# A change to a kernel

A Trainium2 kernel in raw Bass. Each change is traced through the code before it is run; then its result is given, and at the end why.

## The inputs

From the reference program:

~~~python
D_MODEL = 2048
BATCH = 1
SEQ = 256
DEPTH = 2
DEC_BATCH = 8
DEC_SEQ = 8
PAST_LEN = 256
PAGE_SIZE = 128
N_EVEN = (DEPTH + 1) // 2
N_ODD = DEPTH // 2
W_LRU = D_MODEL // 2
H_LRU = 16
BLK_LRU = W_LRU // H_LRU
CONV_LRU = 4
LRU_C = 8.0
H_ATT = 8
DV = (D_MODEL // 2) // H_ATT
DH = DV // 2
W_ATT = H_ATT * DV
W_IN_EVEN = 3 * W_ATT + 2 * W_LRU
W_OUT_EVEN = W_ATT + W_LRU
W_SC = D_MODEL
SC_CONV = 3
D_FF = 4 * D_MODEL
ROPE_THETA = 10000.0
RMS_EPS = 1e-6
Q_BLOCK = 128
NEG_INF = -1e30
kernel_name = "hybrid_rglru_diffattn_shortconv_decode_step"
~~~

The reference program's inputs, by name, type and shape:

~~~text
x_prompt: float32 [1, 256, 2048]
x_sample: float32 [8, 8, 2048]
cache_k: float32 [1, 20, 128, 8, 128]
cache_v: float32 [1, 20, 128, 8, 128]
state_lru_h: float32 [1, 8, 1024]
state_lru_conv: float32 [1, 8, 3, 1024]
state_sconv: float32 [1, 8, 2, 2048]
page_table: int32 [8, 2]
c_prompt: float32 [1, 2048]
c_sample: float32 [8, 2048]
norm_mix: float32 [2, 2048]
norm_mlp: float32 [2, 2048]
ada_mix_w: float32 [2, 2048, 6144]
ada_mix_b: float32 [2, 6144]
ada_mlp_w: float32 [2, 2048, 6144]
ada_mlp_b: float32 [2, 6144]
mlp_w1: float32 [2, 2048, 8192]
mlp_w2: float32 [2, 8192, 2048]
w_in_even: float32 [1, 2048, 5120]
w_out_even: float32 [1, 2048, 2048]
lru_conv_w: float32 [1, 4, 1024]
lru_conv_b: float32 [1, 1024]
lru_wa: float32 [1, 16, 64, 64]
lru_ba: float32 [1, 16, 64]
lru_wx: float32 [1, 16, 64, 64]
lru_bx: float32 [1, 16, 64]
lru_lam: float32 [1, 1024]
q_norm: float32 [1, 64]
k_norm: float32 [1, 64]
lambda_q1: float32 [1, 64]
lambda_k1: float32 [1, 64]
lambda_q2: float32 [1, 64]
lambda_k2: float32 [1, 64]
subln: float32 [1, 128]
w_in_odd: float32 [1, 2048, 6144]
sconv_w: float32 [1, 3, 2048]
w_out_odd: float32 [1, 2048, 2048]
~~~

## The kernel

This version passes the check below. Parts that the changes do not touch are left out, as marked.

~~~python
from contextlib import ExitStack, contextmanager
import numpy as np
import concourse.bass as bass
from concourse import mybir
F32 = mybir.dt.float32
F32R = mybir.dt.float32r
I32 = mybir.dt.int32
ALU = mybir.AluOpType
ACT = mybir.ActivationFunctionType
AX_X = mybir.AxisListType.X
P = 128
D = 2048
KT = D // P
SEQ, NB, DS = 256, 8, 8
TS = NB * DS
T = SEQ + TS
NC = 1 + NB
# ... lines 18 to 20 left out
FF = 8192
BLOCKS = FF // D
PAST, PAGE = 256, 128
PAGES = PAST // PAGE
SLOTS = 4
COLS = 256
GCOLS = 512
WIDE = 6
FIRST = 7
NARROW = 4
LATE = 7
# ... lines 32 to 44 left out
NVEC = _n
# ... lines 46 to 95 left out
        self.base, self.off = 0, 0
# ... lines 97 to 99 left out
    def up(self, n=1):
        self.off += n
        return self.now
@contextmanager
def looped(eng, lo, hi, per):
    if hi - lo == 1:
        yield lo
        return
    before = [(t, t.base, t.off) for t in per]
    with eng.Fori(lo, hi) as i:
        for t, base, off in before:
            t.base, t.off = base + i * per[t], off - lo * per[t]
        yield i
    for t, base, off in before:
        added = t.off - (off - lo * per[t])
        assert added == per[t], f"a turn adds {added}, not {per[t]}"
        t.base, t.off = base, off + (hi - lo) * per[t]
def trunk_kernel(nc, A, O):
    with ExitStack() as ctx:
# ... lines 119 to 125 left out
        def at(name, offset, shape, dt=F32):
            return nc.alloc_sbuf_tensor_at(name, shape, dt, offset=offset)
# ... lines 128 to 131 left out
        TILE = 4 * T
        xT = new("xT", [P, KT, T])
        RH = region(2 * KT * TILE)
        h_hi = at("h_hi", RH, [P, KT, T], F32R)
        h_lo = at("h_lo", RH + KT * TILE, [P, KT, T], F32R)
        RU = region(2 * KT * TILE)
        u_hi = at("u_hi", RU, [P, KT, T], F32R)
        u_lo = at("u_lo", RU + KT * TILE, [P, KT, T], F32R)
        raw = new("raw", [P, SLOTS, 4, COLS])
        RW = region(2 * 4 * SLOTS * 4 * COLS)
        w_hi = at("w_hi", RW, [P, SLOTS, 4, COLS], F32R)
        w_lo = at("w_lo", RW + 4 * SLOTS * 4 * COLS, [P, SLOTS, 4, COLS], F32R)
# ... lines 144 to 176 left out
        RM = region(14848)
        tmp4 = at("tmp4", RM + 4608, [P, 2, 4, T])
        mtmp = at("mtmp", RM + 4608, [P, 2, 2, T])
# ... lines 180 to 220 left out
        mm = ctx.enter_context(nc.psum_tensor("mm", [P, 3, 2, 512], F32))
        aux = ctx.enter_context(nc.psum_tensor("aux", [P, 2, 512], F32))
        acc = aux[:, 1, :]
        acc_gate = mm[:, 2, 1, :]
# ... lines 225 to 230 left out
        late_slot = [late_rows[:, n] for n in range(LATE - 2)] + [second_row, narrow_row]
        def C(name, rows=P):
# ... lines 233 to 250 left out
        hi_ready, lo_ready = sems("hi_ready lo_ready")
        chunk_used = sems("chunk_used")
        pair_free = sems("pair_free")
        relu_out = sems("relu_out")
# ... lines 255 to 257 left out
        late_in = [sem(f"late_in{s}") for s in range(LATE)]
        late_used = sem("late_used")
        narrow_in, second_in = sem("narrow_in"), sem("second_in")
# ... lines 261 to 275 left out
        u_val, u_hi_ready, u_ready = sems("u_val u_hi_ready u_ready")
# ... lines 277 to 292 left out
        st_rowT, st_row = sems("st_rowT st_row")
# ... lines 294 to 296 left out
        def slab(W, row, col):
            def at_chunk(s):
                return W[row + 512 * s:row + 512 * (s + 1), bass.ds(col, COLS)].rearrange("(k p) n -> p k n", p=P)
            return at_chunk
# ... lines 301 to 306 left out
        ADA = [A["ada_mix_w"][0], A["ada_mlp_w"][0], A["ada_mix_w"][1], A["ada_mlp_w"][1]]
        ADA_B = [ROW["ada_mix_b"], ROW["ada_mlp_b"], ROW["ada_mix_b"] + 48, ROW["ada_mlp_b"] + 48]
        GAIN = [ROW["norm_mix"], ROW["norm_mlp"], ROW["norm_mix"] + KT, ROW["norm_mlp"] + KT]
        MOD_READY = [8, 15, 21, 21]
        H_READY = [0, 10, 16, 22]
        UNITS = [(0, 1), (1, 1), (2, 2), (4, 4), (8, 4), (12, 4)]
        X_READY = [1, 9, 41, 49, 81]
# ... lines 314 to 319 stand in the diff
        @block.sync
        def _(sp):
            K, KW, KN = Tally(), Tally(), Tally()
            def load(src):
                slot = K.off % SLOTS
                if not (isinstance(K.now, int) and K.now < SLOTS):
                    sp.wait_ge(lo_ready, K.now - 3)
                sp.dma_start(raw[:, slot, :, :], src).then_inc(landed[slot], 16)
                K.up()
            def load_quad(src):
                for s in range(SLOTS):
                    load(src(s))
            def ada_first(n):
                slot = n % FIRST
                if n >= FIRST:
                    sp.wait_ge(first_used, n - (FIRST - 1))
                sp.dma_start(first_slot(n), ada_slab(ADA[0], n % 8, OPENING[n // 8] * GCOLS)
                             ).then_inc(first_in[slot], 16)
            def ada_wide(a, part, first=0, last=KT):
                for n in range(first, last):
                    slot = KW.now % WIDE
                    if KW.now >= WIDE:
                        sp.wait_ge(wide_used, KW.now - (WIDE - 1))
                    sp.dma_start(wide_slot[slot], ada_rows(ADA[a], P * n, part)).then_inc(wide_in[slot], 16)
                    KW.up()
            def part_rows(W1_sources, a, part, row):
                for n in range(4):
                    sp.wait_ge(narrow_used, KN.now - 1)
                    into, landed_in = ((narrow_row, narrow_in), (second_row, second_in))[n % 2]
                    sp.dma_start(into, ada_rows(ADA[a], row + P * n, part)).then_inc(landed_in, 16)
                    KN.up()
                    for src in W1_sources[2 * n - 2:2 * n + 2] if n % 2 else ():
                        load(src)
            def ada_narrow(a, g, tiles):
                if not (isinstance(KN.now, int) and KN.now == 0):
                    sp.wait_ge(narrow_used, KN.now)
                sp.dma_start(narrow[:, :, :], ada_burst(ADA[a], tiles[0], g * GCOLS)).then_inc(narrow_in, 16)
# ... lines 357 to 400 left out
            sp.wait_ge(first_used, 80 - 80 % FIRST)
# ... lines 402 to 409 left out
            sp.wait_ge(narrow_used, KN.now)
            ada_wide(1, 1, 1, 2)
            sp.wait_ge(chunk_used, 80)
# ... lines 413 to 417 left out
            def late_row(n):
                if n >= LATE:
                    sp.wait_ge(late_used, n - (LATE - 1))
                rows = ada_rows(ADA[2], P * n, 0) if n < KT else ada_rows(ADA[2], P * (n - KT + 2), 1)
                sp.dma_start(late_slot[n % LATE], rows).then_inc(late_in[n % LATE], 16)
            for c in range(8, 32):
                if c == 10:
                    sp.wait_ge(h_ready, 10)
                    sp.wait_ge(wide_used, KW.now)
                for n in LATE_ROWS.get(c, ()):
                    late_row(n)
                load(slab(A["w_out_even"][0], 0, c // 4 * COLS)(c % 4))
            def side_by_side(W, row, col, half, apart=COLS):
# ... lines 431 to 436 stand in the diff
                W1, W2 = mlp_weights(layer)
                with looped(sp, 0, KT // 4, {K: 8}) as j:
                    for half in range(2):
                        load_quad(side_by_side(W1, 0, b * D + j * (2 * COLS), half))
                with looped(sp, 0, KT // 2, {K: 4}) as j:
                    load_quad(inward(W2, b, j))
            def feed_with_ada(b, a, part, after, first=False):
                W1, W2 = mlp_weights(0)
                def turn(first, second, *where):
                    part_rows([f(s) for f in (first, second) for s in range(SLOTS)], *where)
                if first:
# ... lines 448 to 477 stand in the diff
            stores = [0]
            def store(dst, src):
                pool.dma_start(dst, src).then_inc(stored, 16)
                stores[0] += 1
            pool.dma_start(ptab[:, :], A["page_table"].rearrange("(o a) c -> o (a c)", o=1)).then_inc(tab_in, 16)
# ... lines 483 to 529 left out
            for k in range(4):
                cols = slice(512 * k, 512 * k + 512)
# ... lines 532 to 537 left out
        def _(act):
            K, G, U, AG, AF, AN = Tally(), Tally(), Tally(), Tally(), Tally(), Tally()
            N = [0]
            fn = nc.scalar.activation
            def split(n=4):
                for _ in range(n):
                    slot = K.off % SLOTS
                    act.wait_ge(landed[slot], (K.now - slot) * 4 + 16)
                    if not (isinstance(K.now, int) and K.now < SLOTS):
                        act.wait_ge(chunk_used, K.now - 3)
                    fn(w_hi[:, slot], raw[:, slot], ACT.Copy).then_inc(hi_ready, 1)
                    K.up()
            def multiplied(ahead=4):
                act.wait_ge(chunk_used, K.now - ahead)
# ... lines 552 to 630 left out
            def prompt(n, u):
                first, count = UNITS[u]
# ... lines 633 to 637 left out
            def high(n, u):
                first, count = UNITS[u]
# ... lines 640 to 654 left out
            def first_high(n):
                act.wait_ge(h_scaled, 6 * n + 1)
                fn(h_hi[:, 0, 0:SEQ], tmp4[:, 0, 0, 0:SEQ], ACT.Identity, bias=mod[:, n, 0, 0:1]).then_inc(h_prompt, 1)
                act.wait_ge(h_val, 6 * n + 1)
                fn(h_hi[:, 0, SEQ:T], tmp4[:, 0, 0, SEQ:T], ACT.Copy).then_inc(h_hi_ready, 1)
# ... lines 660 to 672 left out
                N[0] += 1
            def rounds(n):
                with looped(act, 0, n, {K: 4}):
                    split()
            def out_rows(k):
# ... lines 678 to 689 stand in the diff
                        hidden(0, i * 4, ahead=2)
                        split(3)
                        hidden(1, i * 4 + 2)
                    if ahead:
                        rounds(8)
# ... lines 695 to 701 stand in the diff
                else:
                    with looped(act, 0, 4, {K: 8, U: 2}) as i:
                        split(5)
                        hidden(0, i * 4, ahead=2)
                        split(3)
# ... lines 707 to 720 left out
            for p in range(4):
# ... lines 722 to 727 left out
                if p == 0:
                    logarithm()
                    act.dma_start(const[:, far], A["const"][:, far]).then_inc(in_far, 16)
# ... lines 731 to 762 left out
            for i in range(17):
# ... lines 764 to 775 left out
                if i != 8:
                    n = i if i < 8 else i - 1
                    tok, cols = (vtok, ktok)[n // 8], slice((n % 8) * P, (n % 8) * P + P)
# ... lines 779 to 875 left out
            fn(lrow[:, 0:512], mm[0:36, 2, 0, :], ACT.Copy)
            fn(lrow[:, 512:1024], aux[0:36, 0, :], ACT.Copy).then_inc(l_row, 1)
            rounds(5)
            split(2)
            norm()
# ... lines 881 to 894 stand in the diff
            for n in range(2):
                fn(srow_out[:, 512 * n:512 * n + 512], aux[0:18, n, :], ACT.Copy)
                last_copy = fn(srow_out[:, 1024 + 512 * n:1536 + 512 * n], mm[0:18, 2, n, :], ACT.Copy)
            last_copy.then_inc(st_row, 1)
            rounds(6)
# ... lines 900 to 904 left out
        def _(dve):
            K, G, U, steps = Tally(), Tally(), Tally(), Tally()
            G.off = 2
            N = [0]
# ... lines 909 to 912 left out
            def settle():
                dve.wait_ge(vec_steps, steps.now)
            def split(n=4):
                for _ in range(n):
                    slot = K.off % SLOTS
                    dve.wait_ge(hi_ready, K.now + 1)
                    v.tensor_tensor(w_lo[:, slot], raw[:, slot], w_hi[:, slot].bitcast(F32), ALU.subtract
                                    ).then_inc(lo_ready, 1)
                    K.up()
            def multiplied(ahead=4):
                dve.wait_ge(chunk_used, K.now - ahead)
# ... lines 924 to 957 left out
            AG, AT, X, R, SQ = Tally(), Tally(), Tally(), Tally(), Tally()
# ... lines 959 to 1215 left out
            def outward(n, squares=True, mid=None):
                per = {K: 8, G: 2, X: 2, steps: 2}
# ... lines 1218 to 1249 left out
            def out_rows(k):
                for tt, rows in ((0, P), (2, TS)):
                    dve.wait_ge(yt_t, 3 * k + tt + 1)
                    v.tensor_copy(ytok[0:rows, tt, 512 * k:512 * k + 512], out_bank(tt)[0:rows, :]).then_inc(y_rows, 1)
            def mlp(n, last, parts=False):
                def hidden(r, j):
                    R.up()
                    dve.wait_ge(relu_out, R.now)
                    v.tensor_tensor(mtmp[:, r], mtmp[:, r], mtmp[:, r], ALU.mult).then_inc(u_val, 1)
                    U.up()
# ... lines 1260 to 1271 stand in the diff
                        NU.up(4)
                    if ahead:
                        outward(n, squares, (lambda: ada_part(2, 2, acc_gate, narrow_used, NU.now)) if gate else None)
                    else:
                        for j in range(7):
                            if j in OUT_AFTER:
                                split(2)
                                out_rows(OUT_AFTER[j])
                                split(2)
                            else:
                                split()
                            residual(j % 2, 2 * j, n)
                        residual(1, 14, n, ahead=0)
# ... lines 1285 to 1296 stand in the diff
            NU = Tally()
            def project(r, j, ahead=4):
                multiplied(ahead)
                v.tensor_copy(pj[:, bass.ds(j, 2), :], mm[:, r, :, 0:T]).then_inc(pair_free, 1)
                G.up()
            def conv_and_gelu(i):
                gate = pj[:, bass.ds(i * 2 + 24, 2), :]
# ... lines 1304 to 1321 left out
                def gelu(n):
# ... lines 1323 to 1326 left out
                    elif n == 2:
                        v.tensor_tensor(g_tmp[:, :, :], g_tmp[:, :, :], gate, ALU.mult).then_inc(g_poly, 1)
# ... lines 1329 to 1452 left out
            def s_columns(b):
                now, before = 8 * (b % 4), 8 * ((b - 1) % 4)
# ... lines 1455 to 1481 left out
            def low(n, turn):
                first = 4 * n if n < 2 else 16 + 4 * n
                dve.wait_ge(y_hi, turn)
                v.tensor_tensor(h_lo[:, 4 * n:4 * n + 4, :], pj[:, first:first + 4, :],
                                h_hi[:, 4 * n:4 * n + 4, :].bitcast(F32), ALU.subtract).then_inc(h_ready, 1)
# ... lines 1487 to 1490 left out
            def samples_back():
                dve.wait_ge(s_back, 1)
                for n in range(4):
                    rows, cols = slice(4 * (n % 2), 4 * (n % 2) + 4), slice(SEQ + 32 * (n // 2), SEQ + 32 * (n // 2) + 32)
# ... lines 1495 to 1516 left out
            with looped(dve, 1, 3, {K: 8, G: 2, X: 2, SQ: 2, steps: 4}) as i:
# ... lines 1518 to 1520 left out
                residual(1, i * 4 + 2, 0, squares=True)
            ada_part(2, 0, acc, late_used, KT)
            last_pairs(0)
            norm()
            mlp(1, 0, True)
# ... lines 1526 to 1534 stand in the diff
                step(v.tensor_tensor(c_p[:, :, 2:2 + SEQ], mm[:, 1, :, 0:SEQ], mtmp[:, 0, :, 0:SEQ], ALU.mult))
                G.up(2)
                v.tensor_tensor(c_s[:, :, :, 2:2 + DS], mm[:, 1, :, SEQ:T].rearrange("p t (b q) -> p t b q", b=NB),
                                mtmp[:, 0, :, SEQ:T].rearrange("p t (b q) -> p t b q", b=NB), ALU.mult).then_inc(pair_free, 2)
                dve.wait_ge(pair_free, G.now)
                v.tensor_copy(stage[:, bass.ds(j * 2, 2), 0:2], c_p[:, :, SEQ:SEQ + 2])
                v.tensor_copy(stage[:, bass.ds(j * 2, 2), 2:18].rearrange("p t (b k) -> p t b k", k=2),
                              c_s[:, :, :, DS:DS + 2])
                dve.wait_ge(u_ready, U.now)
                for k in range(3):
                    if k:
                        settle()
                    for m in range(2):
                        w = vec[:, bass.ds(j * 2 + (ROW["sconv_w"] + k * KT + m), 1)]
                        out_p = mtmp[:, 1, m, 0:SEQ]
                        out_s = mtmp[:, 1, m, SEQ:T].rearrange("p (b q) -> p b q", b=NB)
                        if k == 0:
                            v.tensor_scalar(out_p, c_p[:, m, 0:SEQ], w, None, ALU.mult)
                            ins = v.tensor_scalar(out_s, c_s[:, m, :, 0:DS], w, None, ALU.mult)
                        else:
                            v.scalar_tensor_tensor(out_p, c_p[:, m, k:k + SEQ], w, out_p, ALU.mult, ALU.add)
# ... lines 1556 to 1562 stand in the diff
                U.up()
# ... lines 1564 to 1569 stand in the diff
            out_rows(3)
        @block.tensor
        def _(pe):
            K, G, R, F, KF, KW, KN = Tally(), Tally(), Tally(), Tally(), Tally(), Tally(), Tally()
            N = [0]
            def mul(out, lhsT, rhs, first, last):
                return nc.tensor.matmul(out, lhsT, rhs, start=first, stop=last)
            def pair(r, hi, lo, inputs=None, free=None, count=G, before=None, between=None):
                pe.wait_ge(*(free or (pair_free, G.now + 1)))
                for s in range(SLOTS):
                    slot = K.off % SLOTS
                    if before is not None:
                        before(s)
                    pe.wait_ge(lo_ready, K.now + 1)
                    for kk in range(4):
                        k = 4 * s + kk
                        if inputs is not None:
                            inputs(s, kk)
                        for m in range(2):
                            out, cols = mm[:, r, m, 0:T], slice(P * m, P * m + P)
                            mul(out, w_hi[:, slot, kk, cols], hi[:, k, :], k == 0, False)
                            mul(out, w_hi[:, slot, kk, cols], lo[:, k, :], False, False)
                            ins = mul(out, w_lo[:, slot, kk, cols], hi[:, k, :], False, k == KT - 1)
                    ins.then_inc(chunk_used, 1)
                    K.up()
                    if between is not None:
                        between(s)
                count.up()
            def last_pair(r, hi, lo):
                pe.wait_ge(pair_free, G.now + 1)
                for s in range(SLOTS):
                    slot = K.off % SLOTS
                    pe.wait_ge(lo_ready, K.now + 1)
                    for m, kk in ((m, kk) for m in range(2) for kk in range(4)) if s == 3 else (
                            (m, kk) for kk in range(4) for m in range(2)):
                        k = 4 * s + kk
                        out, cols = mm[:, r, m, 0:T], slice(P * m, P * m + P)
# ... lines 1607 to 1614 left out
            def both_pairs(hi, lo, free, inputs=None, count=G, before=None):
                def product(r, k, w, last=False):
                    for m in range(2):
                        out, cols = mm[:, r, m, 0:T], slice(P * m, P * m + P)
                        mul(out, w_hi[:, w, k % 4, cols], hi[:, k, :], k == 0, False)
                        mul(out, w_hi[:, w, k % 4, cols], lo[:, k, :], False, False)
                        ins = mul(out, w_lo[:, w, k % 4, cols], hi[:, k, :], False, k == KT - 1)
                    if last:
                        ins.then_inc(chunk_used, 1)
                done = 0
                if inputs:
                    done = 2
                    for n in range(2):
                        pe.wait_ge(*free[n])
                    if before is not None:
                        before(0)
                    pe.wait_ge(lo_ready, K.now + 2)
                    inputs(0, 0, True)
                    for part in range(2):
                        if part:
                            inputs(0, 0)
                        for r in range(2):
                            w = (K.off + r) % SLOTS
                            for m in range(2):
                                out, cols = mm[:, r, m, 0:T], slice(P * m, P * m + P)
# ... lines 1640 to 1649 left out
                for n in range(done, 2 * SLOTS):
                    r, s, slot = n % 2, n // 2, K.off % SLOTS
                    if n < 2:
                        pe.wait_ge(*free[n])
                    if before is not None:
                        before(n)
                    pe.wait_ge(lo_ready, K.now + 1)
                    for kk in range(4):
                        if inputs and r == 0:
                            inputs(s, kk)
# ... lines 1660 to 1665 stand in the diff
                    pair(1, hi, lo)
                    n -= 2
                if n:
                    with looped(pe, 0, n // 2, {K: 8, G: 2}):
                        pair(0, hi, lo)
# ... lines 1671 to 1674 left out
            def ada_first(count):
                for n in range(KF.now, KF.now + count):
                    slot, c = n % FIRST, n % 8
                    if c == 0 and n:
                        pe.wait_ge(ada_copied, F.now)
                    pe.wait_ge(first_in[slot], 16 * (n // FIRST + 1))
# ... lines 1681 to 1683 left out
            def part_tile(bank, k, row):
                cols = row.rearrange("p (t s i) -> p s t i", s=4, i=32)
                for n in range(4):
                    strip = slice(32 * n, 32 * n + 32)
                    ins = mul(bank[strip, :].rearrange("p (t i) -> p t i", i=32), cs[:, k, :], cols[:, n], k == 0, k == KT - 1)
                return ins
            def ada_wide():
                slot, k = KW.now % WIDE, KW.now % KT
                if k == 0:
                    pe.wait_ge(ada_turned, KW.now // KT + 1)
                pe.wait_ge(wide_in[slot], 16 * (KW.now // WIDE + 1))
                part_tile(acc, k, wide_slot[slot]).then_inc(wide_used, 1)
                KW.up()
            def ada_two(bank, k):
                for n in range(2):
                    pe.wait_ge((narrow_in, second_in)[n], 16 * (IN[n] + 1))
                    part_tile(bank, k + n, (narrow_row, second_row)[n]).then_inc(narrow_used, 1)
                    IN[n] += 1
            def ada_part(bank, k):
                pe.wait_ge(narrow_in, KN.now * 16 + 16)
                part_tile(bank, k, narrow_row).then_inc(narrow_used, 1)
                KN.up()
            def ada_narrow(tiles):
                if tiles[0] == 0 and not (isinstance(F.now, int) and F.now == 0):
                    pe.wait_ge(ada_copied, F.now)
                pe.wait_ge(narrow_in, KN.now * 16 + 16)
# ... lines 1710 to 1713 left out
            def fold():
# ... lines 1715 to 1718 left out
                for t in range(4):
                    ins = mul(folded[:, NC * t:NC * t + NC], ares[:, P * t:P * t + P], C("fold"), True, True)
                ins.then_inc(fold_done, 1)
            def turn_with_part(hi, lo, bank, first, inputs=None, free=(None, None), count=G, after=None):
                def burst(first):
                    return lambda s: ada_part(bank, first + s // 2) if s % 2 == 0 else None
                pair(0, hi, lo, inputs, free[0], count, before=burst(first))
                pair(1, hi, lo, None, free[1]() if free[1] else None, count, before=burst(first + 2), between=after)
            def turn_with_two(hi, lo, bank, first, inputs=None, free=(None, None), count=G):
                def burst(first):
                    return lambda s: ada_two(bank, first) if s == 0 else None
                pair(0, hi, lo, inputs, free[0], count, before=burst(first))
# ... lines 1731 to 1741 stand in the diff
                def burst(first):
                    return lambda s: ada_narrow(range(first + 2 * s, first + 2 * s + 4)) if s % 2 == 0 else None
                pair(0, hi, lo, inputs, free[0], count, before=burst(0))
                pair(1, hi, lo, None, free[1]() if free[1] else None, count, before=burst(8),
                     between=after or (lambda s: fold() if s == 2 else None))
            def h_inputs(count):
                def wait(s, kk, high=False):
                    if high:
                        pe.wait_ge(h_hi_ready, 6 * H_READY.index(count) + 1)
                    elif s == 0 and kk < 3:
                        pe.wait_ge(h_ready, count + kk + 1)
                    elif kk == 0:
                        pe.wait_ge(h_ready, count + s + 3)
                return wait
            def half_pair(r, s, inside=None):
                slot = K.off % SLOTS
                pe.wait_ge(lo_ready, K.now + 1)
                pe.wait_ge(h_ready, 6 + (s + 2) % 4 + 1)
                for kk in range(4):
                    for m in range(2):
                        out, cols = mm[:, r, m, 0:T], slice(P * m, P * m + P)
# ... lines 1763 to 1768 left out
                ins.then_inc(chunk_used, 1)
# ... lines 1770 to 1785 left out
            def turn(out, in_, rows=P):
                return nc.tensor.transpose(out, in_, const[0:rows, 0:rows])
# ... lines 1788 to 1792 left out
            def x_tiles(half):
                pe.wait_ge(in_x[half], 32)
                for j in range(8 * half, 8 * half + 8):
                    if j >= 4:
                        pe.wait_ge((x_even, x_odd)[j % 2], (j - 4) // 2 + 1)
                    for tt in range(3):
                        rows = P if tt < 2 else TS
# ... lines 1800 to 1814 left out
            for a in range(3):
                rows = min(P, NVEC - P * a)
# ... lines 1817 to 1962 left out
            def s_sums(b):
                pe.wait_ge(s_w, b + 1)
                for k in range(3):
                    rows, at_col = P if k < 2 else TS, 64 * k
                    ins = mul(mm[0:rows, 2, b % 2, at_col:at_col + 64], s_s[:, b % 2, P * k:P * k + rows], C("comb"), True, True)
                ins.then_inc(s_wT, 1)
            def s_values(b):
# ... lines 1970 to 1972 left out
                for half in range(2):
                    for k in range(3):
                        rows = P if k < 2 else TS
# ... lines 1976 to 2007 left out
            pe.wait_ge(pair_free, G.now + 2)
# ... lines 2009 to 2022 left out
            for j in range(LT):
                bank = (mm[0:36, 2, 0, :], aux[0:36, 0, :])[j // 4]
# ... lines 2025 to 2028 left out
            for j in range(1, 6):
                def burst(s):
                    for n in range(4 * j - 4, 4 * j) if s == 0 and j < 5 else ():
                        pe.wait_ge(late_in[n % LATE], 16 * (n // LATE + 1))
                        part_tile(acc, n, late_slot[n % LATE]).then_inc(late_used, 1)
                if j < 5:
                    pair(j % 2, h_hi, h_lo, before=burst)
            last_pair(1, h_hi, h_lo)
            def u_block():
# ... lines 2038 to 2049 stand in the diff
                    with looped(pe, 1, 3 if b == BLOCKS - 1 else 4, {K: 8, G: 2}):
                        for r in range(2):
                            pair(r, u_hi, u_lo)
                    if b == BLOCKS - 1:
                        pair(0, u_hi, u_lo)
                        last_pair(1, u_hi, u_lo)
            def out_turns(k):
                pe.wait_ge(x_ready, X_READY[4] - (0, 2, 4, 6)[3 - k])
                if k:
                    pe.wait_ge(y_tok, k)
                    pe.wait_ge(y_rows, 2 * k)
                for tt in range(3):
                    rows = P if tt < 2 else TS
                    for m in range(4):
                        ins = turn(out_bank(tt)[0:rows, P * m:P * m + P], xT[:, 4 * k + m, P * tt:P * tt + rows])
# ... lines 2065 to 2073 stand in the diff
                    if b < BLOCKS - 1:
                        with looped(pe, 1, 4, {K: 8, G: 2}):
                            for r in range(2):
                                pair(r, u_hi, u_lo)
                    else:
                        for j in range(2, 8):
                            pair(j % 2, u_hi, u_lo)
                            if j in OUT_AFTER:
                                out_turns(OUT_AFTER[j])
            UB = Tally()
            IN = [KN.now, 0]
            pe.wait_ge(l_row, 1)
# ... lines 2086 to 2095 stand in the diff
            for j in range(KT):
                bank = aux[0:18, j // 4, :] if j < 8 else mm[0:18, 2, (j - 8) // 4, :]
                ins = turn(bank[:, P * (j % 4):P * (j % 4) + P], stage[:, j, :])
            ins.then_inc(st_rowT, 1)
            pair(1, u_hi, u_lo)
# ... lines 2101 to 2123 left out
def kernel(**inputs):
# ... lines 2125 to 2129 left out
    A = {name: nc.dram_tensor(f"in_{name}", a.shape, mybir.dt.from_np(a.dtype), kind="ExternalInput").ap()
# ... lines 2131 to 2135 left out
~~~

## The check

Each version is built for the chip and then run in the instruction-level simulator with its race detector on. The run must end, and the outputs must be finite and agree with the reference within bounds. A version can fail by a data race, a semaphore race, a deadlock, NaN or inf, wrong values, a read of memory that it has not written, or a refusal by the build. The simulator fills memory that was never written with NaN and refuses most reads of bytes that still belong to an earlier tile.

## Change 1, to the kernel above

~~~diff
--- before.py
+++ after.py
@@ -314,6 +314,7 @@
         OUT_AFTER = {3: 0, 5: 1, 6: 2}
         OPENING = [0, 4, 1, 5, 2, 6, 3, 7, 8, 9]
         BURSTS = [2, 2, 1, 1, 1, 1, 0, 0]
+        FIRST_BLOCK = [(8, 0, 2), (1, 1, 2), (1, 2, 2), (7, 0, 2), (1, 1, 2), (7, 0, 2), (1, 1, 2), (4, 2, 2)]
         LATE_ROWS = {10: [0], 11: [1], 12: [2], 13: [3], 14: [4], 15: [5], 16: [6], 20: [7], 21: [8], 22: [9], 23: [10],
                      24: [11], 25: [12], 26: [13], 27: [14], 28: [15],
                      30: [16], 31: [17]}
@@ -431,6 +432,13 @@
                 return lambda n: slab(W, row, col + n % 2 * apart)(2 * half + n // 2)
             def mlp_weights(layer):
                 return A["mlp_w1"][layer], A["mlp_w2"][layer].rearrange("(b s k p) n -> b s p k n", b=BLOCKS, s=SLOTS, p=P)
+            def three_abreast(W, cols):
+                return [slab(W, 0, c)(q) for q in range(SLOTS) for c in cols]
+            def first_block(W1):
+                out = three_abreast(W1, [n * COLS for n in range(3)])
+                for n in (3, 5):
+                    out += [slab(W1, 0, (n + m) * COLS)(q) for q in range(SLOTS) for m in range(2)]
+                return out + [slab(W1, 0, 7 * COLS)(q) for q in range(SLOTS)]
             def inward(W2, b, j):
                 return lambda s: W2[bass.ds(b, 1), s, :, :, bass.ds(j * COLS, COLS)].rearrange("o p k n -> p (o k) n")
             def feed_forward(layer, b):
@@ -448,30 +456,42 @@
                     for n, (into, landed_in) in enumerate(((narrow_row, narrow_in), (second_row, second_in))):
                         sp.dma_start(into, ada_rows(ADA[a], P * n, part)).then_inc(landed_in, 16)
                         KN.up()
-                    load_quad(side_by_side(W1, 0, 0, 1))
-                    load_quad(side_by_side(W1, 0, 2 * COLS, 0))
-                with looped(sp, 1 if first else 0, 3, {K: 8, KN: 4}) as j:
-                    turn(side_by_side(W1, 0, b * D + j * (2 * COLS), 1), side_by_side(W1, 0, b * D + (j + 1) * (2 * COLS), 0),
-                         a, part, j * (4 * P))
-                turn(side_by_side(W1, 0, b * D + 6 * COLS, 1), inward(W2, b, 0), a, part, 12 * P)
+                    chunks = first_block(W1)
+                    for src in chunks[4:12]:
+                        load(src)
+                    for j in range(1, 3):
+                        part_rows(chunks[4 + 8 * j:12 + 8 * j], a, part, j * (4 * P))
+                    part_rows(chunks[28:32] + [inward(W2, b, 0)(q) for q in range(SLOTS)], a, part, 12 * P)
+                else:
+                    with looped(sp, 0, 3, {K: 8, KN: 4}) as j:
+                        turn(side_by_side(W1, 0, b * D + j * (2 * COLS), 1),
+                             side_by_side(W1, 0, b * D + (j + 1) * (2 * COLS), 0), a, part, j * (4 * P))
+                    turn(side_by_side(W1, 0, b * D + 6 * COLS, 1), inward(W2, b, 0), a, part, 12 * P)
                 turn(inward(W2, b, 1), inward(W2, b, 2), 2, 2, b * (4 * P))
                 with looped(sp, 3, KT // 2, {K: 4}) as j:
                     load_quad(inward(W2, b, j))
                 if after is not None:
                     load_quad(side_by_side(W1, 0, after, 0))
-            load_quad(side_by_side(A["mlp_w1"][0], 0, 0, 0))
+            for src in first_block(A["mlp_w1"][0])[0:4]:
+                load(src)
             sp.wait_ge(late_used, KT)
             feed_with_ada(0, 2, 1, D, True)
             with looped(sp, 1, BLOCKS - 1, {K: 64, KN: 20}) as b:
                 feed_with_ada(b, 3, b - 1, (b + 1) * D)
             feed_with_ada(3, 3, 2, None)
-            with looped(sp, 1, KT // 2 + 1, {K: 12}) as j:
+            for src in three_abreast(A["w_in_odd"][0], (D, 2 * D, 0)):
+                load(src)
+            with looped(sp, 2, KT // 2 + 1, {K: 12}) as j:
                 end = sp.snap(j * COLS)
                 for half in range(2):
                     load_quad(side_by_side(A["w_in_odd"][0], 0, end + (D - COLS), half, D))
                 load_quad(slab(A["w_in_odd"][0], 0, end - COLS))
             matrix(A["w_out_odd"][0], 8)
-            with looped(sp, 0, BLOCKS, {K: 64}) as b:
+            for src in first_block(A["mlp_w1"][1]):
+                load(src)
+            with looped(sp, 0, KT // 2, {K: 4}) as j:
+                load_quad(inward(mlp_weights(1)[1], 0, j))
+            with looped(sp, 1, BLOCKS, {K: 64}) as b:
                 feed_forward(1, b)
         @block.gpsimd
         def _(pool):
@@ -678,12 +698,19 @@
                 act.wait_ge(yt_t, 3 * k + 2)
                 fn(ytok[:, 1, 512 * k:512 * k + 512], out_bank(1), ACT.Copy).then_inc(y_tok, 1)
             def mlp(last):
-                def hidden(r, j, ahead=4):
+                def hidden(r, j, ahead=4, buf=None):
                     multiplied(ahead)
-                    fn(mtmp[:, r], mm[:, r, :, 0:T], ACT.Relu).then_inc(relu_out, 1)
+                    kept = mtmp[:, r if buf is None else buf]
+                    fn(kept, mm[:, r, :, 0:T], ACT.Relu).then_inc(relu_out, 1)
                     act.wait_ge(u_val, U.now + 1)
-                    fn(u_hi[:, bass.ds(j, 2), :], mtmp[:, r], ACT.Copy).then_inc(u_hi_ready, 1)
+                    fn(u_hi[:, bass.ds(j, 2), :], kept, ACT.Copy).then_inc(u_hi_ready, 1)
                     U.up()
+                def first_block():
+                    for p, (n, r, ahead) in enumerate(FIRST_BLOCK):
+                        split(n)
+                        hidden(r, 2 * p, ahead, p % 2)
+                    split(2)
+                    rounds(7)
                 def block_(ahead):
                     with looped(act, 0, 4, {K: 8, U: 2}) as i:
                         split(5)
@@ -695,7 +722,8 @@
                     else:
                         rounds(7)
                         split(2)
-                with looped(act, 0, BLOCKS - 1, {K: 64, U: 8}):
+                first_block()
+                with looped(act, 1, BLOCKS - 1, {K: 64, U: 8}):
                     block_(1)
                 if not last:
                     block_(0)
@@ -881,14 +909,17 @@
             mlp(0)
             norm()
             G.off = 44 + 8 + 32
-            with looped(act, 0, KT // 2, {K: 12, G: 3}) as j:
-                split(5)
+            def conv_pair(j, before, after):
+                split(before)
                 multiplied(2)
                 fn(mtmp[:, 0], mm[:, 0, :, 0:T], ACT.Copy).then_inc(c_copied, 1)
-                split(7)
+                split(after)
                 G.up(3)
                 act.wait_ge(pair_free, G.now + 2)
                 fn(u_hi[:, bass.ds(j * 2, 2), :], mtmp[:, 1], ACT.Copy).then_inc(u_hi_ready, 1)
+            conv_pair(0, 8, 4)
+            with looped(act, 1, KT // 2, {K: 12, G: 3}) as j:
+                conv_pair(j, 5, 7)
             split()
             act.wait_ge(st_rowT, 1)
             act.wait_ge(stored, 128)
@@ -1260,12 +1291,18 @@
                     dve.wait_ge(u_hi_ready, U.now)
                     v.tensor_tensor(u_lo[:, bass.ds(j, 2), :], mtmp[:, r], u_hi[:, bass.ds(j, 2), :].bitcast(F32),
                                     ALU.subtract).then_inc(u_ready, 1)
-                def block_(ahead, part=None, squares=False, gate=False):
-                    with looped(dve, 0, 4, {K: 8, R: 2, U: 2}) as i:
-                        split(5)
-                        hidden(0, i * 4)
-                        split(3)
-                        hidden(1, i * 4 + 2)
+                def block_(ahead, part=None, squares=False, gate=False, first=False):
+                    if first:
+                        for p, (count, _, _) in enumerate(FIRST_BLOCK):
+                            split(count)
+                            hidden(p % 2, 2 * p)
+                        split(2)
+                    else:
+                        with looped(dve, 0, 4, {K: 8, R: 2, U: 2}) as i:
+                            split(5)
+                            hidden(0, i * 4)
+                            split(3)
+                            hidden(1, i * 4 + 2)
                     if part is not None:
                         NU.up(16)
                         ada_part(*part, acc, narrow_used, NU.now)
@@ -1285,12 +1322,13 @@
                 per = {G: 8, R: 8, U: 8, X: 8, steps: 8}
                 if parts:
                     NU.up(22)
-                    block_(1, (2, 1))
+                    block_(1, (2, 1), first=True)
                     with looped(dve, 1, BLOCKS - 1, {K: 64, AG: 1, AT: 1, NU: 20, **per}) as b:
                         block_(1, (3, b - 1))
                     block_(1, (3, 2), squares=True, gate=True)
                 else:
-                    with looped(dve, 0, BLOCKS - last, {K: 64, **per}):
+                    block_(1, first=True)
+                    with looped(dve, 1, BLOCKS - last, {K: 64, **per}):
                         block_(1)
                     if last:
                         block_(0)
@@ -1526,9 +1564,9 @@
             step(v.memset(c_p[:, :, 0:2], 0.0))
             norm()
             Z = Tally()
-            with looped(dve, 0, KT // 2, {K: 12, G: 3, U: 1, steps: 5, Z: 1}) as j:
-                split(8)
-                multiplied()
+            def conv_pair(j, before, before_ahead):
+                split(before)
+                multiplied(before_ahead)
                 Z.up()
                 dve.wait_ge(c_copied, Z.now)
                 step(v.tensor_copy(c_s[:, :, :, 0:2], sc_hist[:, bass.ds(j * 2, 2), :, :]))
@@ -1556,7 +1594,7 @@
                             ins = v.scalar_tensor_tensor(out_s, c_s[:, m, :, k:k + DS], w, out_s, ALU.mult, ALU.add)
                     step(ins)
                 settle()
-                split()
+                split(12 - before)
                 multiplied()
                 G.up()
                 v.tensor_tensor(mtmp[:, 1], mtmp[:, 1], mm[:, 2, :, 0:T], ALU.mult).then_inc(pair_free, 1)
@@ -1564,6 +1602,9 @@
                 dve.wait_ge(u_hi_ready, U.now)
                 v.tensor_tensor(u_lo[:, bass.ds(j * 2, 2), :], mtmp[:, 1], u_hi[:, bass.ds(j * 2, 2), :].bitcast(F32),
                                 ALU.subtract).then_inc(u_ready, 1)
+            conv_pair(0, 10, 3)
+            with looped(dve, 1, KT // 2, {K: 12, G: 3, U: 1, steps: 5, Z: 1}) as j:
+                conv_pair(j, 8, 4)
             outward(2)
             norm()
             mlp(3, 1)
@@ -1660,6 +1701,51 @@
                         product(r, 4 * s + kk, slot, kk == 3)
                     K.up()
                 count.up(2)
+            def three_pairs(hi, lo, free, inputs, count, before=None):
+                def product(r, k, w, last=False):
+                    for m in range(2):
+                        out, cols = mm[:, r, m, 0:T], slice(P * m, P * m + P)
+                        mul(out, w_hi[:, w, k % 4, cols], hi[:, k, :], k == 0, False)
+                        mul(out, w_hi[:, w, k % 4, cols], lo[:, k, :], False, False)
+                        ins = mul(out, w_lo[:, w, k % 4, cols], hi[:, k, :], False, k == KT - 1)
+                    if last:
+                        ins.then_inc(chunk_used, 1)
+                for n in range(2):
+                    pe.wait_ge(*free[n])
+                if before is not None:
+                    before(0)
+                pe.wait_ge(lo_ready, K.now + 2)
+                inputs(0, 0, True)
+                for part in range(2):
+                    if part:
+                        inputs(0, 0)
+                    for r in range(2):
+                        w = (K.off + r) % SLOTS
+                        for m in range(2):
+                            out, cols = mm[:, r, m, 0:T], slice(P * m, P * m + P)
+                            if part:
+                                mul(out, w_hi[:, w, 0, cols], lo[:, 0, :], False, False)
+                            else:
+                                mul(out, w_hi[:, w, 0, cols], hi[:, 0, :], True, False)
+                                mul(out, w_lo[:, w, 0, cols], hi[:, 0, :], False, False)
+                for kk in range(1, 4):
+                    inputs(0, kk)
+                    for r in range(2):
+                        product(r, kk, (K.off + r) % SLOTS, kk == 3)
+                K.up(2)
+                for n in range(2, 3 * SLOTS):
+                    r, q, slot = n % 3, n // 3, K.off % SLOTS
+                    if n == 2:
+                        pe.wait_ge(*free[2])
+                    if before is not None:
+                        before(n)
+                    pe.wait_ge(lo_ready, K.now + 1)
+                    for kk in range(4):
+                        if r == 0:
+                            inputs(q, kk)
+                        product(r, 4 * q + kk, slot, kk == 3)
+                    K.up()
+                count.up(3)
             def pairs(n, hi, lo, inputs=None):
                 if inputs is not None:
                     pair(0, hi, lo, inputs)
@@ -1731,11 +1817,7 @@
                 pair(1, hi, lo, None, free[1]() if free[1] else None, count, before=burst(first + 2))
             def both_with_two(hi, lo, bank, first, free, inputs=None):
                 def burst(n):
-                    if n == 4 and inputs:
-                        for late in (KT, KT + 1):
-                            pe.wait_ge(late_in[late % LATE], 16 * (late // LATE + 1))
-                            part_tile(bank, late - KT + 2, late_slot[late % LATE]).then_inc(late_used, 1)
-                    elif n % 4 == 0:
+                    if n % 4 == 0:
                         ada_two(bank, first + n // 2)
                 both_pairs(hi, lo, free, inputs, R, burst)
             def turn_with_ada(hi, lo, inputs=None, free=(None, None), count=G, after=None):
@@ -2038,12 +2120,30 @@
                 base, off = UB.base, UB.off
                 UB.up(8)
                 return lambda s, kk: pe.wait_ge(u_ready, base + (off + 2 * s + 2)) if kk == 0 else None
+            def first_block(count, rows=None):
+                def at(start):
+                    return None if rows is None else lambda n: rows(start + n)
+                three_pairs(h_hi, h_lo, [(pair_free, G.now + 1), (pair_free, G.now + 2), (pair_free, G.now + 2)],
+                            h_inputs(count), R, at(0))
+                both_pairs(h_hi, h_lo, ((relu_out, R.now - 2), (relu_out, R.now - 1)), None, R, at(12))
+                both_pairs(h_hi, h_lo, ((relu_out, R.now - 1), (relu_out, R.now)), None, R, at(20))
+                pair(2, h_hi, h_lo, None, (relu_out, R.now - 4), R, at(28))
+            def rows_at(n):
+                if n == 4:
+                    for late in (KT, KT + 1):
+                        pe.wait_ge(late_in[late % LATE], 16 * (late // LATE + 1))
+                        part_tile(acc, late - KT + 2, late_slot[late % LATE]).then_inc(late_used, 1)
+                elif n % 4 == 0:
+                    ada_two(acc, n // 2)
             def mlp_with_parts(count):
                 for b in range(BLOCKS):
                     pe.wait_ge(ada_turned, b + 4)
-                    both_with_two(h_hi, h_lo, acc, 0, ((pair_free, G.now + 1), (pair_free, G.now + 2)), b == 0 and h_inputs(count))
-                    for i in range(1, 4):
-                        both_with_two(h_hi, h_lo, acc, 4 * i, ((relu_out, R.now - 1), (relu_out, R.now)))
+                    if b == 0:
+                        first_block(count, rows_at)
+                    else:
+                        both_with_two(h_hi, h_lo, acc, 0, ((pair_free, G.now + 1), (pair_free, G.now + 2)))
+                        for i in range(1, 4):
+                            both_with_two(h_hi, h_lo, acc, 4 * i, ((relu_out, R.now - 1), (relu_out, R.now)))
                     relu = R.now
                     turn_with_two(u_hi, u_lo, acc_gate, 4 * b, u_block(),
                                   ((relu_out, relu - 1), lambda: (relu_out, relu)))
@@ -2065,9 +2165,13 @@
                     ins.then_inc(yt_t, 1)
             def mlp(count):
                 for b in range(BLOCKS):
-                    both_pairs(h_hi, h_lo, ((pair_free, G.now + 1), (pair_free, G.now + 2)), b == 0 and h_inputs(count), R)
-                    with looped(pe, 1, 4, {K: 8, R: 2}):
-                        both_pairs(h_hi, h_lo, ((relu_out, R.now - 1), (relu_out, R.now)), None, R)
+                    if b == 0:
+                        pe.wait_ge(st_row, 1)
+                        first_block(count)
+                    else:
+                        both_pairs(h_hi, h_lo, ((pair_free, G.now + 1), (pair_free, G.now + 2)), None, R)
+                        with looped(pe, 1, 4, {K: 8, R: 2}):
+                            both_pairs(h_hi, h_lo, ((relu_out, R.now - 1), (relu_out, R.now)), None, R)
                     u_inputs = u_block()
                     pair(0, u_hi, u_lo, u_inputs, (relu_out, R.now - 1))
                     pair(1, u_hi, u_lo, None, (relu_out, R.now))
@@ -2086,10 +2190,10 @@
             norm()
             mlp_with_parts(10)
             norm()
-            def three(inputs=None):
-                both_pairs(h_hi, h_lo, ((pair_free, G.now), (pair_free, G.now + 1)), inputs)
+            def three():
+                both_pairs(h_hi, h_lo, ((pair_free, G.now), (pair_free, G.now + 1)))
                 pair(2, h_hi, h_lo, None, (pair_free, G.now))
-            three(h_inputs(16))
+            three_pairs(h_hi, h_lo, [(pair_free, G.now + n) for n in range(3)], h_inputs(16), G)
             with looped(pe, 1, KT // 2, {K: 12, G: 3}):
                 three()
             pair(0, u_hi, u_lo, lambda s, kk: pe.wait_ge(u_ready, 32 + 2 * s + 2) if kk == 0 else None)
~~~

### Trace

1. The diff, hunk by hunk.
 - `FIRST_BLOCK` is a table of (splits, PSUM pair r, ahead) for eight column pairs.
 - SP: new `three_abreast` and `first_block` orders. The first MLP block, the first conv pair and the second MLP's first block load chunks in that order. Touches `raw`, `landed`, `narrow_row`, `second_row`.
 - ACT `hidden` gains `buf`. `first_block` reads `mm[:, r]` for r in 0, 1, 2, then runs `split(2)` and `rounds(7)`. The block loop now starts at 1.
 - ACT `conv_pair(0, 8, 4)` is peeled from the loop.
 - DVE `block_(first=True)` follows `FIRST_BLOCK`, and `conv_pair(0, 10, 3)` is peeled.
 - PE: new `three_pairs` over `mm` pairs 0, 1, 2. `both_with_two` loses its late rows, which move to `rows_at`. New PE `first_block`, a `st_row` wait in `mlp`, and `three_pairs` for the first conv turn.

2. Load order. `first_block(W1)` gives 12 chunks as q-major triples, two sets of 8 as q-major pairs, then 4: 12 + 16 + 4 = 32. PE takes `n % 3` for 12, `n % 2` for 8 and 8, then a `pair` of 4. The orders agree. In the feed version SP loads chunks 0-3, 4-11, 12-19, 20-27, then 28-31 with `inward(W2, b, 0)`. That is 36 chunks, as before. The conv order (D, 2D, 0) agrees with the loop's order: two columns D apart, then the third.

3. PSUM pair order. Pairs p = 0..7 use r = 0, 1, 2, 0, 1, 0, 1, 2 on PE, and the table gives ACT the same r values. PE frees: at R = 3, waits relu 1 and 2 for r 0 and 1. At R = 5, waits 4 and 5. For p = 7, R = 7 and the wait is `R.now - 4` = 3, the relu of p = 2. Each names the last reader of its own r, so these close.

4. ACT thresholds. The steady block has `split(5)` then `ahead=2`. Pair r = 0 of `both_pairs` ends with chunk 6, count 7, so ACT must enter a block four chunks ahead: 4 + 5 - 2 = 7. In the new table, starting at 4, K after each split is 12, 13, 14, 21, 22, 29, 30, 34. Less 2: 10, 11, 12, 19, 20, 27, 28, 32. Pair ends on PE: three-pair chunks 9, 10, 11 give 10, 11, 12; then 19, 20, 27, 28, 32. All match.

5. `mtmp` buffers. ACT writes `mtmp[:, p % 2]` and DVE uses `hidden(p % 2, 2 * p)`, so the names agree. Is p + 2 writing a buffer that DVE still reads for p? At p + 1 ACT waits on `u_val`, which DVE raises after its p work, including the `u_lo` subtract of p earlier in program order. DVE is FIFO, but the skill page on VectorE warns that issue order alone is not visibility for a read after write. Here a read precedes a later instruction's completion on the same engine, and the old alternation had the same distance. No new exposure shows.

6. PE late rows. `rows_at(4)` multiplies rows KT and KT + 1 with `late_in` waits, k = 2 and 3. `rows_at(0)` does k = 0, 1; n = 8, 12, ..., 28 do k = 4, 6, ..., 14. In `both_pairs` with no inputs, `before(n)` runs for n = 0..7, giving 12..19 and 20..27. In `pair`, s = 0 gives 28. All 16 k values occur once.

7. The new use of `mm[:, 2, 1]`. `acc_gate = mm[:, 2, 1, :]` is the accumulator of the gate parts. Before the change the hidden pairs used only r = 0 and 1. Now p = 2 and p = 7 put results in `mm[:, 2, m, 0:T]`, m = 1 included. Is the read of p = 7 finished before PE writes `acc_gate`?
 After `first_block`, R = 8, so `relu = R.now` is 8. Then `turn_with_two(u_hi, u_lo, acc_gate, 4 * b, u_block(), ((relu_out, relu - 1), ...))` calls `pair(0, ...)`. Its first wait is `relu_out` >= 7. Next, at s = 0, `before(0)` calls `ada_two(acc_gate, 0)`, before the `lo_ready` wait and before any `u_ready` wait.
 ACT's relu of p = 7 reads `mm[:, 2, :, 0:T]` and raises `relu_out` to 8. Count 7 comes from p = 6, so the wait does not cover this read.

8. Does another wait cover it? `ada_two` waits on `narrow_in` and `second_in`. SP issues those rows after loading chunks 32-35; chunk 35's load waits `lo_ready` >= 32, which is chunk 31. DVE runs `split(4)` up to K = 34 before its `hidden` of p = 7, so `lo_ready` = 32 does not wait for relu 8. SP's other wait is `narrow_used`, raised by PE at n = 28, before pair 7 is even multiplied. Neither includes relu 8.
 In time: ACT starts the relu when `chunk_used` reaches 32, exactly when PE leaves pair 7. PE's next wait, relu 7, is normally met already, and the rows were requested while pair 7 was running. So `part_tile` with `start=True` writes all 512 columns of bank (2, 1) on all four strips while ACT reads 320 of them. The skill page on PSUM says that two engines on one bank and quadrant at once collide and are not arbitrated. This is an unordered write against a read.

9. ACT totals. `block_(1)` splits 32 + 32 = 64. The new `first_block` splits 30 + 2 + 28 = 60, since `rounds(7)` gives 28. DVE's first block splits 32 and then `outward`, where the dictionaries require 64 for the block. Does ACT catch up elsewhere? After it comes `looped(act, 1, BLOCKS - 1, {K: 64, U: 8})`, with no extra split.
 So ACT enters block 1 at K = 64, not 68. `split(5)` gives 69 and `multiplied(2)` waits `chunk_used` >= 67, while pair 0 ends at 71. ACT reads `mm[:, 0]` while PE may write chunk 68 into it: another race. ACT then waits for `u_val`, which DVE raises only after its own `split(5)`, needing `hi_ready` 73 while ACT has made 69. That is a deadlock in block 1, but later than step 7.

10. Remaining places. ACT conv pair 0: 4 + 8 - 2 = 10, the end of pair 0 of three. DVE: 4 + 10 - 3 = 11, the end of pair 1. Both split 12 in all, so these close. In `mlp`, `pe.wait_ge(st_row, 1)` covers ACT's copies out of `mm[0:18, 2]`, the last of which carries the increment. The other users of `mm` pair 2 before layer 0's block lie partly in lines left out.

11. Ranking. First met is the `acc_gate` write in block 0 of the first MLP, against ACT's relu of the eighth pair: one bank, no wait between. Next, in block 1, is the early relu read of `mm[:, 0]`. Only after that do ACT and DVE stop on `u_val` and `hi_ready`. The forecast is a data race, with the hang of step 9 as the alternative if the run gets past the conflict unnoticed.

Verdict before the run: it fails with a data race (chance of passing: 3 in 100).

### Result

The version failed with a data race.

~~~text
PsumBankConflict: PSUM bank conflict (core 0): Activation READ(mm) and the earlier PE WRITE(mm) both use PSUM bank 5, partitions 0-31, and nothing orders them: the earlier instruction is PE instruction #4785 and engine Activation is only synchronized with PE instructions through #4784.
Prior Instruction I-13552 :  PE Matmult wait:S[narrow_in]>=512 out=[dt.float32@mm_set+2560:[[3072, 32], [1, 512]]] in=[dt.float32@narrow_57_set:[[2048, 128], [128, 16], [1, 32]], dt.float32@cs_85_set:[[512, 128], [1, 32]]] start_tensor_calc=True stop_tensor_calc=False tile_size=(128, 32) tile_position=(0, 0) 
Current Instruction I-3369 : ACT Activation wait:S[chunk_used]>=144 out=[dt.float32@mtmp_88_set+640:[[1280, 128], [1, 640]]] in=[dt.float32@mm_set+2048:[[3072, 128], [512, 2], [1, 320]], 0, 1, 0] func=ActivationFunctionType.Relu  update:S[relu_out]++1
~~~

## Trying a fix

Step 7: PE writes `acc_gate` at mm+2560 (bank 5) while ACT's eighth relu, behind `chunk_used` >= 144, reads pair 2. Block 0's first wait needs all eight relus, `relu`, not `relu - 1`. Step 9's four missing ACT splits are mended too, by `rounds(8)`.

~~~diff
--- before.py
+++ after.py
@@ -711,5 +711,5 @@
                         hidden(r, 2 * p, ahead, p % 2)
                     split(2)
-                    rounds(7)
+                    rounds(8)
                 def block_(ahead):
                     with looped(act, 0, 4, {K: 8, U: 2}) as i:
@@ -2147,5 +2147,5 @@
                     relu = R.now
                     turn_with_two(u_hi, u_lo, acc_gate, 4 * b, u_block(),
-                                  ((relu_out, relu - 1), lambda: (relu_out, relu)))
+                                  ((relu_out, relu if b == 0 else relu - 1), lambda: (relu_out, relu)))
                     with looped(pe, 1, 3 if b == BLOCKS - 1 else 4, {K: 8, G: 2}):
                         for r in range(2):
~~~

The wait stands before `ada_two`, so the gate write follows ACT's last read of pair 2. It closes no cycle: the eighth relu needs chunks 32 and 33 split and PE's finished chunk 31, but no gate row. With 30 + 2 + 32 = 64 splits, ACT enters block 1 four chunks ahead, as DVE does. The main risk is an unseen user of pair 2 in the left-out lines before the conv turn or the second MLP. Chance of passing: 84 in 100.

The patched version passed the check.

The run confirms that the two edits together pass; neither was tested alone, so that `rounds(8)` is needed rests on the code's count. It was not run on a chip. The edit to the PE wait, the second hunk, cures the race, since the gate burst now follows the eighth relu. It gives up the overlap, in block 0, of that relu with the burst and with the outward pair behind it. The change's load and pair order stay. No further place shows in the printed lines.

## Why change 1 failed

The deciding rule, that two engines never share one PSUM bank and quadrant at once, comes from the Trainium skill's PSUM page and the message. The old kernel was protected because its hidden pairs used only r = 0 and 1. A chip is exposed too: the page reports an error and wrong reads, and the write itself can destroy the results.

The trace in hindsight. Steps 7 and 8 decided it, by the real cause, with the right pair, bank and missing wait.

Step 9's second fault is real in the code: 30 + 2 + 28 = 60 splits against 64. The early read and the later stop that step 9 derives were not run: the race came first, and both faults were mended in one patch.

The result settles the order between steps 7 and 9. Step 10's remark on other users of pair 2 rests on left-out lines; the patched version's pass raised nothing there.

To carry over. When a change puts matmul results into a PSUM bank that also holds another accumulator, check in both directions that TensorE's writes there are ordered, directly or through other waits, against every access by another engine to the same bank and quadrant. A wait for the reader of the pair that the accumulator runs beside does not by itself give that order.
